# A change to a kernel

A Trainium2 kernel in raw Bass. Each change is traced through the code before it is run; then its result is given, and at the end why.

## The inputs

From the reference program:

~~~python
D_MODEL = 1024
BATCH = 1
SEQ = 512
DEPTH = 2
DEC_BATCH = 1
DEC_SEQ = 1024
PAST_LEN = 128
HEAD_DIM = 64
GRID_W = 64
Q_BLOCK = 128
ROT_DIM = HEAD_DIM // 4
ROPE_THETA = 500000.0
AXIAL_THETA = 10000.0
A_PATTERNS = ((128, 1), (512, 4), (2048, 16))
A_HEADS_PER_GROUP = 4
A_GROUPS = len(A_PATTERNS)
A_WIDTH = A_GROUPS * A_HEADS_PER_GROUP * HEAD_DIM
A_OUT = A_HEADS_PER_GROUP * HEAD_DIM
B_Q_HEADS = 12
B_KV_HEADS = 4
B_Q_WIDTH = B_Q_HEADS * HEAD_DIM
B_KV_WIDTH = B_KV_HEADS * HEAD_DIM
AB_IN = 3 * A_WIDTH + B_Q_WIDTH + 2 * B_KV_WIDTH
AB_OUT = A_OUT + B_Q_WIDTH
C_Q_HEADS = 16
C_KV_HEADS = 4
C_RADIUS = 128
C_Q_WIDTH = C_Q_HEADS * HEAD_DIM
C_KV_WIDTH = C_KV_HEADS * HEAD_DIM
C_IN = C_Q_WIDTH + 2 * C_KV_WIDTH
N_EXPERTS = 16
EXPERT_FF = 1024
CAPACITY_FACTOR = 2
N_EVEN = (DEPTH + 1) // 2
N_ODD = DEPTH // 2
NEG_INF = -1e30
EPS = 1e-6
kernel_name = "hybrid_dilated_axial_sink_ec_encoder"
_drawn_inputs = setup_inputs
def setup_inputs(seed: int = 0) -> dict:
    key = jax.random.key(seed)
    ks = jax.random.split(key, 20)
    f32 = jnp.float32
    def nrm(k, shape, scale):
        return jax.random.normal(k, shape, f32) * scale
    def gain(k, shape):
        return 1.0 + 0.05 * jax.random.normal(k, shape, f32)
    return {
        "x_prompt": nrm(ks[0], (BATCH, SEQ, D_MODEL), 1.0),
        "x_sample": nrm(ks[1], (DEC_BATCH, DEC_SEQ, D_MODEL), 1.0),
        "norm_mix": gain(ks[2], (DEPTH, D_MODEL)),
        "norm_ffn": gain(ks[3], (DEPTH, D_MODEL)),
        "w_in_ab": nrm(ks[4], (N_EVEN, D_MODEL, AB_IN), D_MODEL ** -0.5),
        "qn_a": gain(ks[5], (N_EVEN, A_GROUPS, HEAD_DIM)),
        "kn_a": gain(ks[6], (N_EVEN, A_GROUPS, HEAD_DIM)),
        "qn_b": gain(ks[7], (N_EVEN, HEAD_DIM)),
        "kn_b": gain(ks[8], (N_EVEN, HEAD_DIM)),
        "w_out_ab": nrm(ks[9], (N_EVEN, AB_OUT, D_MODEL), AB_OUT ** -0.5),
        "w_in_c": nrm(ks[10], (N_ODD, D_MODEL, C_IN), D_MODEL ** -0.5),
        "qn_c": gain(ks[11], (N_ODD, HEAD_DIM)),
        "kn_c": gain(ks[12], (N_ODD, HEAD_DIM)),
        "sink_c": nrm(ks[13], (N_ODD, C_Q_HEADS), 0.5),
        "w_out_c": nrm(ks[14], (N_ODD, C_Q_WIDTH, D_MODEL), C_Q_WIDTH ** -0.5),
        "w_router": nrm(ks[15], (DEPTH, D_MODEL, N_EXPERTS), D_MODEL ** -0.5),
        "w_gate": nrm(ks[16], (DEPTH, N_EXPERTS, D_MODEL, EXPERT_FF), D_MODEL ** -0.5),
        "w_up": nrm(ks[17], (DEPTH, N_EXPERTS, D_MODEL, EXPERT_FF), D_MODEL ** -0.5),
        "w_down": nrm(ks[18], (DEPTH, N_EXPERTS, EXPERT_FF, D_MODEL), EXPERT_FF ** -0.5),
    }
def setup_inputs(seed=0):
    import zlib
    import numpy as np
    out = dict(_drawn_inputs(seed))
    spreads = {}
    factors = {'norm_mix': 2.91,
     'qn_a': 5.127,
     'kn_a': 5.827,
     'qn_b': 5.88,
     'kn_b': 5.768,
     'qn_c': 5.93,
     'kn_c': 6.644,
     'sink_c': 8.0}
    for name, (base, spread) in spreads.items():
        noise = np.random.default_rng([zlib.crc32(name.encode()), seed]).standard_normal(out[name].shape)
        drawn = base * np.exp(spread * noise) if base else spread * noise
        out[name] = __import__('jax').numpy.asarray(drawn.astype(out[name].dtype))
    for name, factor in factors.items():
        out[name] = (out[name] * factor).astype(out[name].dtype)
    return out
~~~

## The kernel

This version passes the check below. Parts that the changes do not touch are left out, as marked.

~~~python
from contextlib import ExitStack
import numpy as np
import concourse.bass as bass
from concourse import mybir
F32 = mybir.dt.float32
F32R = mybir.dt.float32r
U32 = mybir.dt.uint32
ALU = mybir.AluOpType
ACT = mybir.ActivationFunctionType
AX = mybir.AxisListType
P = 128
SEQ, DEC_SEQ = 512, 1024
TOK = SEQ + DEC_SEQ
NT = TOK // P
PT = SEQ // P
D = 1024
KD = D // P
HD = 64
# ... lines 19 to 21 left out
NE, FF = 16, 1024
CAP_P, CAP_S = 2 * SEQ // NE, 2 * DEC_SEQ // NE
CAP = CAP_P + CAP_S
EPS = 1e-6
SCALE = HD ** -0.5
# ... lines 27 to 42 left out
    for kind in ("a1", "a4", "a16"):
# ... lines 44 to 59 left out
class Phase:
# ... lines 61 to 64 left out
    def sb(self, name, shape, dt=F32):
        return self.mem.enter_context(self.nc.sbuf_tensor(f"{name}_{self.state['n']}", shape, dt))
    def psum(self, name, shape):
        return self.mem.enter_context(self.nc.psum_tensor(f"{name}_{self.state['n']}", shape, F32))
    def sem(self, name):
        s = self.sems.enter_context(self.nc.semaphore(f"{name}_{self.state['n']}"))
        self.names.append(s)
        return s
    def pool_dma_sem(self, name):
        return self.state["kept"].enter_context(self.nc.semaphore(f"{name}_{self.state['n']}"))
# ... lines 75 to 82 left out
class Chain:
    def __init__(self, eng, sem, base=0):
        self.eng, self.sem, self.base, self.n = eng, sem, base, 0
    def link(self, ins):
        ins.then_inc(self.sem, 1)
        self.n += 1
        self.eng.wait_ge(self.sem, self.base + self.n)
# ... lines 90 to 92 left out
def spread(ap, axis, n):
    ap = ap.unsqueeze(axis)
    shape = list(ap.shape)
    shape[axis] = n
    return ap.broadcast_to(shape)
def exact3(eng, out, a, b, start, stop):
    (ah, al), (bh, bl) = a, b
    eng.matmul(out, ah, bh, start=start, stop=False)
    eng.matmul(out, ah, bl, start=False, stop=False)
    return eng.matmul(out, al, bh, start=False, stop=stop)
def pipeline(eng, stages, peel=0):
    deepest = max(lag for _, lag in stages)
    first = min(NT, (max(deepest + 2, peel) + 1) // 2 * 2)
    def step(s, par):
        for stage, lag in stages:
            if not isinstance(s, int) or 0 <= s - lag < NT:
# ... lines 109 to 111 left out
    if first < NT:
        with eng.Fori(first // 2, NT // 2) as i:
            for b in range(2):
                step(2 * i + b, b)
    for s in range(NT, NT + deepest):
# ... lines 117 to 122 left out
def norm_phase(nc, state, x_rows, gain, identity, hT):
    ph = Phase(nc, state)
    hTh, hTl = hT
# ... lines 126 to 134 left out
    pst = ph.psum("pst", [P, 2, KD, P])
# ... lines 136 to 141 left out
    def cols(n):
        return slice(n * P, (n + 1) * P) if isinstance(n, int) else bass.ds(n * P, P)
    with nc.Block() as block:
        @block.sync
        def _(sp):
# ... lines 147 to 155 left out
        def _(act):
            def square(n, b):
# ... lines 158 to 160 left out
                act.activation(sq[:, :], xb[:, b, :], ACT.Square, accum_out=ss[:, b:b + 1]).then_inc(squared, 1)
            def high(n, b):
                act.wait_ge(turned, n + 1)
                act.copy(hTh[:, :, cols(n)], pst[:, b]).then_inc(high_out, 1)
            pipeline(act, [(square, 0), (high, 1)])
        @block.gpsimd
        def _(pool):
            pool.memset(half[:, :], -0.5).then_inc(order, 1)
            pool.wait_ge(order, 1)
            def root(n, b):
                wait_alone(pool, squared, n + 1, tally)
                pool.tensor_scalar(ms[:, b:b + 1], ss[:, b:b + 1], 1.0 / D, EPS, ALU.mult, ALU.add).then_inc(order, 1)
# ... lines 173 to 177 left out
        def _(dve):
            dve.wait_ge(const_in, 32)
            def scale(n, b):
                dve.wait_ge(rstd_ready, n + 1)
                after(dve, turned, n - 1)
                dve.scalar_tensor_tensor(hb[:, b, :], xb[:, b, :], rstd[:, b:b + 1], gb[:, :],
                                         ALU.mult, ALU.mult).then_inc(h_ready, 1)
            def low(n, b):
                dve.wait_ge(high_out, n + 1)
                dve.tensor_tensor(hTl[:, :, cols(n)], pst[:, b], hTh[:, :, cols(n)].bitcast(F32),
                                  ALU.subtract).then_inc(low_out, 1)
            pipeline(dve, [(scale, 0), (low, 1)])
        @block.tensor
        def _(pe):
            pe.wait_ge(const_in, 32)
            def turn(n, b):
                pe.wait_ge(h_ready, n + 1)
                after(pe, low_out, n - 1)
                for k in range(KD):
                    ins = pe.transpose(pst[:, b, k, :], hb[:, b, k * P:(k + 1) * P], ident[:, :])
                ins.then_inc(turned, 1)
            pipeline(pe, [(turn, 0)])
    ph.close()
def token_tile(row, t, kind):
    g = t >= PT
    stride, first, n, u = STRIDES[kind][g], SEQ * g, (SEQ, DEC_SEQ)[g], t - PT * g
    r, part = divmod(u, n // stride // P)
    by = row[:, first:first + n].rearrange("p (i r) -> p r i", r=stride)
    return by[:, r, part * P:(part + 1) * P]
def segments(kind, nq):
    out = []
    for lo, hi, h in [(0, PT, h) for h in range(nq)] + [(PT, NT, h) for h in range(nq)]:
# ... lines 210 to 223 left out
def plan(kind, nq):
    units, segs = [], segments(kind, nq)
    while segs:
        n = 2 if len(segs) > 1 and segs[0][3] <= 4 and segs[1][3] <= 4 else 1
        take, segs = segs[:n], segs[n:]
        blocks = [(c, j) for c, s in enumerate(take) for j in range(s[3])]
        units.append((take, [blocks[k:k + BLK] for k in range(0, len(blocks), BLK)]))
    return units
def attention_phase(nc, state, name, steps, hT, identity, masks, table, sink=None):
    ph = Phase(nc, state)
    hTh, hTl = hT
# ... lines 235 to 239 left out
    NC = (nq + 2 * nkv) * HD
    KC = 512 if name == "b" else 3 * P
    W = 64 if name == "b" else 16
    S1, R1 = (2, 16) if name == "b" else (1, 8)
    raw_out = name == "a"
    OC = REC if raw_out else HD
    TC = (nq + 2 * nkv) * P
    plans = [plan(s["kind"], nq) for s in steps]
    AB = 1 if name == "b" else 0
    unit0, batch0, dv0, ac0 = [0], [0], [0], [0]
    for pl in plans:
        nb = sum(len(b) for _, b in pl)
        unit0.append(unit0[-1] + len(pl))
# ... lines 253 to 258 stand in the diff
    wl = ph.sb("wl", [P, KD, NC], F32R)
    gains = ph.sb("gains", [P, NS, nh * HD])
    rope = ph.sb("rope", [P, NS, NT, 2, W])
    ident = ph.sb("ident", [P, P])
    identr = ph.sb("identr", [P, P], F32R)
    half = ph.sb("half", [P, nh])
    sq = ph.sb("sq", [P, 2, nh * HD])
# ... lines 266 to 268 left out
    qn = ph.sb("qn", [P, 2, nh * HD])
    qx = ph.sb("qx", [P, 2, nh, W])
    qc = ph.sb("qc", [P, nh, W])
    QS = ph.sb("QS", [P, 2, nq, 2, HD], F32R)
    KS = ph.sb("KS", [P, 2, nkv, 2, 2, HD], F32R)
    qT = ph.sb("qT", [P, nq, TOK], F32R)
    kT = ph.sb("kT", [P, nkv, 2, TOK], F32R)
# ... lines 276 to 285 stand in the diff
        maskf = prob[:, :, :].rearrange("p a b -> p (a b)")[:, 0:MW]
        maskr = ph.sb("maskr", [P, MW], F32R)
    if sink is not None:
# ... lines 289 to 296 stand in the diff
    psP = ph.psum("psP", [P, 2, 512])
    const_in, w_in = ph.sem("const_in"), ph.sem("w_in")
    w_split, consts_ready = ph.sem("w_split"), ph.sem("consts_ready")
    projected, squared, v_out = ph.sem("projected"), ph.sem("squared"), ph.sem("v_out")
    summed, rstd_ready, normed = ph.sem("summed"), ph.sem("rstd_ready"), ph.sem("normed")
    rotated, split, turned = ph.sem("rotated"), ph.sem("split"), ph.sem("turned")
    q_out, k_out = ph.sem("q_out"), ph.sem("k_out")
    scored, max_ready, exp_done = ph.sem("scored"), ph.sem("max_ready"), ph.sem("exp_done")
    p_turned, pT_dve, pT_act = ph.sem("p_turned"), ph.sem("pT_dve"), ph.sem("pT_act")
    pv_done, o_done = ph.sem("pv_done"), ph.sem("o_done")
# ... lines 307 to 309 left out
    store0 = [16 * sum(st["stores"] for st in steps[:s]) for s in range(NS + 1)]
    ST = store0[NS]
    NCONST = 2 + NS + (masks is not None) + (sink is not None)
    with nc.Block() as block:
        @block.sync
        def _(sp):
# ... lines 316 to 318 left out
            for s, st in enumerate(steps):
                sp.dma_start(gains[:, s, :], st["gain"]).then_inc(const_in, 16)
            if masks is not None:
                sp.dma_start(maskf, masks).then_inc(const_in, 16)
            if sink is not None:
                sp.dma_start(sinks[:, :], sink).then_inc(const_in, 16)
            with sp.Fori(0, turns) as g:
                for s, st in enumerate(steps):
                    for q in range(WQ):
                        sp.wait_ge(w_split, (g * NS + s) * WQ + q + 1)
                        sp.dma_start(wraw[:, :, :], st["w"][g].rearrange("p (q k c) -> q p k c", q=WQ, c=NC)[q])\
# ... lines 330 to 332 left out
        def _(pool):
            pool.sem_inc(w_split, 1)
            chain = Chain(pool, pool_order)
            PER = (NT * 2 + WQ) * NS
            pool.memset(half[:, :], -0.5).then_inc(half_ready, 1)
            pool.wait_ge(half_ready, 1)
            with pool.Fori(0, turns) as g:
                chain.base, chain.n = g * PER, 0
                for s, st in enumerate(steps):
                    wait_alone(pool, projected, g * TT + s * NT + 1, tally)
                    for q in range(WQ):
                        ks = slice(q * KD // WQ, (q + 1) * KD // WQ)
                        wait_alone(pool, w_in, 16 * ((g * NS + s) * WQ + q) + 16, tally)
                        chain.link(pool.tensor_copy(wh[:, ks, :], wraw[:, :, :]))
                        pool.tensor_tensor(wl[:, ks, :], wraw[:, :, :], wh[:, ks, :].bitcast(F32),
# ... lines 348 to 350 left out
                    for t in range(NT):
                        b, n = t % 2, g * TT + s * NT + t
                        wait_alone(pool, summed, n + 1, tally)
                        chain.link(pool.tensor_scalar(ms[:, b, :], ss[:, b, :], 1.0 / HD, EPS, ALU.mult, ALU.add))
                        pool.tensor_tensor(rstd[:, b, :], ms[:, b, :], half[:, :], ALU.pow).then_inc(rstd_ready, 1)
                        wait_alone(pool, normed, n + 1, tally)
                        chain.link(pool.tensor_tensor(qn[:, b, :], qn[:, b, :], gains[:, s, :], ALU.mult))
                        x = qn[:, b, :].rearrange("p (h c) -> p h c", c=HD)
                        sn = rope[:, s, t, 1, :]
                        for a in range(S1):
                            for f in range(2):
                                c0, c1 = (2 * a + f) * R1, (2 * a + 1 - f) * R1
                                ins = pool.tensor_tensor(qx[:, b, :, c0:c0 + R1], x[:, :, c1:c1 + R1],
                                                         spread(sn[:, c0:c0 + R1], 1, nh), ALU.mult)
                        ins.then_inc(rotated, 1)
                assert chain.n == PER
        @block.scalar
        def _(act):
            act.sem_inc(exp_done, 1)
# ... lines 370 to 379 stand in the diff
                            act.wait_ge(projected, n + 2)
                            if t >= 2:
                                act.wait_ge(summed, n - 1)
                            act.activation(sq[:, b, :], psP[:, b, 0:nh * HD], ACT.Square).then_inc(squared, 1)
# ... lines 384 to 420 stand in the diff
        @block.vector
        def _(dve):
            dve.sem_inc(o_done, 1)
            dve.wait_ge(const_in, 16 * NCONST)
            if masks is not None:
                dve.tensor_copy(maskr[:, :], maskf).then_inc(consts_ready, 1)
            dve.tensor_copy(identr[:, :], ident[:, :]).then_inc(consts_ready, 1)
            chain = Chain(dve, dve_order)
            PER = sum(NT * 3 + len(pl) * (1 + (not raw_out) + (sink is not None)) for pl in plans)
            with dve.Fori(0, turns) as g:
                chain.base, chain.n = g * PER, 0
                if sink is not None:
                    dve.wait_ge(exp_done, g * UT + 1)
                    dve.tensor_copy(sinkg[:, :], sinks[:, bass.ds(g * nq, nq)]).then_inc(sink_ready, 1)
                    dve.wait_ge(sink_ready, 2 * g + 1)
# ... lines 436 to 445 stand in the diff
                            dve.wait_ge(squared, n + 1)
                            dve.tensor_reduce(ss[:, b, :], sq[:, b, :].rearrange("p (h c) -> p h c", c=HD),
# ... lines 448 to 453 stand in the diff
                            x = qn[:, a, :].rearrange("p (h c) -> p h c", c=HD)
                            chain.link(dve.tensor_tensor(qc[:, :, :], x[:, :, 0:W],
                                                         spread(rope[:, s, tt, 0, :], 1, nh), ALU.mult))
                            chain.link(dve.tensor_tensor(x[:, :, 0:W], qc[:, :, :], qx[:, a, :, :], ALU.add))
                            if tt >= 2:
                                dve.wait_ge(turned, n - 2)
                            xk = spread(x[:, nq:nh, :], 2, 2)
                            dve.tensor_copy(QS[:, a, :, 0, :], x[:, 0:nq, :])
                            chain.link(dve.tensor_copy(KS[:, a, :, 0, :, :], xk))
                            dve.tensor_tensor(QS[:, a, :, 1, :], x[:, 0:nq, :], QS[:, a, :, 0, :].bitcast(F32), ALU.subtract)
                            dve.tensor_tensor(KS[:, a, :, 1, :, :], xk, KS[:, a, :, 0, :, :].bitcast(F32),
                                              ALU.subtract).then_inc(split, 1)
                        if t < NT:
                            dve.wait_ge(rstd_ready, n + 1)
                            dve.wait_ge(v_out, n + 1)
# ... lines 469 to 501 stand in the diff
                                        dve.wait_ge(pv_done, g * BT + batch0[s] + m - 2)
# ... lines 503 to 532 stand in the diff
            pe.sem_inc(projected, 1)
            pe.wait_ge(consts_ready, 1 + (masks is not None))
            with pe.Fori(0, turns) as g:
                for s, st in enumerate(steps):
                    pe.wait_ge(w_split, (g * NS + s + 1) * WQ + 1)
                    def turn(n, t):
                        b = t % 2
                        pe.wait_ge(split, n + 1)
                        if t:
                            pe.wait_ge(q_out, n)
                            pe.wait_ge(k_out, n)
                        for h in range(nq):
                            pe.transpose(psQ[:, h * P:(h + 1) * P],
                                         QS[:, b, h, :, :].rearrange("p a c -> p (a c)").bitcast(F32), ident[:, :])
                        for h in range(nkv):
                            for a in range(2):
                                c = (nq + 2 * h + a) * P
# ... lines 550 to 569 stand in the diff
                            pe.wait_ge(exp_done, ub + u)
                        need = [max(max(x[1], x[2] + x[3] - 1) for x in y[0]) for y in pl[:u + 1]]
                        if u == 0 or need[u] > max(need[:u]):
                            pe.wait_ge(q_out, g * TT + s * NT + need[u] + 1)
                            pe.wait_ge(k_out, g * TT + s * NT + need[u] + 1)
                        for c, (h, t, k0, nk, mask) in enumerate(pl[u][0]):
                            for w0 in range(0, nk * P, 512):
                                w = min(512, nk * P - w0)
                                out = psS[:, u % 2, c * 512 + w0:c * 512 + w0 + w]
                                q = qT[:, h, t * P:(t + 1) * P]
                                ks = slice(k0 * P + w0, k0 * P + w0 + w)
                                kv = min(h, nkv - 1)
                                pe.matmul(out, q, kT[:, kv, 0, ks], start=True, stop=False)
                                ins = pe.matmul(out, q, kT[:, kv, 1, ks], start=False, stop=mask is None)
                                if mask is not None:
                                    ins = pe.matmul(out, identr[:, :], maskr[:, mask:mask + w], start=False, stop=True)
                        ins.then_inc(scored, 1)
                    def copied(m):
                        if m % 2 == AB:
                            pe.wait_ge(pT_act, g * AT + ac0[s] + m // 2 + 1)
                        else:
                            pe.wait_ge(pT_dve, g * DT + dv0[s] + m // 2 + 1)
                    def weigh(u, m, blocks):
                        copied(m)
                        for q, (c, j) in enumerate(blocks):
                            h, t, k0, nk, mask = pl[u][0][c]
                            if c == 0 and j == 0 and u >= 2:
                                pe.wait_ge(o_done, ub + u)
# ... lines 598 to 605 stand in the diff
                            for x in range(max(0, m - 2), m):
                                copied(x)
                            turn(g * TT + s * NT + NT - 1, NT - 1)
# ... lines 609 to 615 stand in the diff
                                copied(m - 2)
                            for q, (c, j) in enumerate(blocks):
                                ins = pe.transpose(psT[:, m % 2, q * P:(q + 1) * P],
                                                   prob[:, u % 2, c * KC + j * P:c * KC + (j + 1) * P], ident[:, :])
                            ins.then_inc(p_turned, 1)
                            if late:
                                weigh(*late)
                            late = (u, m, blocks)
# ... lines 624 to 626 left out
def output_phase(nc, state, o_parts, arec, w_out, x_rows, gain, w_router, identity, y_rows, h_rows, aff):
    ph = Phase(nc, state)
    wraw = ph.sb("wraw", [P, 2, KD // WQ, D])
    wh = ph.sb("wh", [P, KD, D], F32R)
    wl = ph.sb("wl", [P, KD, D], F32R)
    wr = ph.sb("wr", [P, KD, NE])
# ... lines 633 to 640 left out
    oTh = ph.sb("oTh", [P, 2, KD, P], F32R)
    oTl = ph.sb("oTl", [P, 2, KD, P], F32R)
    hT = ph.sb("hT", [P, KD, P])
# ... lines 644 to 646 left out
    if arec is not None:
# ... lines 648 to 652 left out
    ps_t = ph.psum("ps_t", [P, KD, P])
    ps_y = ph.psum("ps_y", [P, D])
    ps_h = ph.psum("ps_h", [P, KD, P])
# ... lines 656 to 669 left out
    ME = arec is not None
    OIN = len(o_parts) + ME
    MERGE = 6
    tiles = lambda rows: rows.rearrange("(t p) d -> t p d", p=P)
    with nc.Block() as block:
        @block.sync
        def _(sp):
# ... lines 677 to 699 left out
            for b in range(2):
                sp.wait_ge(y_st[b], 16 * NT // 2)
                sp.wait_ge(h_st[b], 16 * NT // 2)
        @block.gpsimd
        def _(pool):
            chain = Chain(pool, pool_order)
            chain.link(pool.memset(half[:, :], -0.5))
            for q in range(WQ):
                ks = slice(q * KD // WQ, (q + 1) * KD // WQ)
                pool.wait_ge(w_in[q % 2], 16 * (q // 2) + 16)
                chain.link(pool.tensor_copy(wh[:, ks, :], wraw[:, q % 2]))
                pool.tensor_tensor(wl[:, ks, :], wraw[:, q % 2], wh[:, ks, :].bitcast(F32), ALU.subtract).then_inc(w_split, 1)
            def root(n, b):
                wait_alone(pool, squared, n + 1, tally)
                pool.tensor_scalar(ms[:, :], ss[:, :], 1.0 / D, EPS, ALU.mult, ALU.add).then_inc(pool_order, 1)
# ... lines 715 to 718 left out
        def _(act):
            def merge(n, b):
                act.wait_ge(merge_max, n + 1)
                act.activation(re[:, :, :], rw[:, :, :], ACT.Exp).then_inc(merge_exp, 1)
            def o_high(n, b):
                act.wait_ge(turned, n + 1)
                after(act, multiplied, n - 1)
                act.copy(oTh[:, b], ps_t[:, :, :]).then_inc(oh_out, 1)
            def affinity(n, b):
                act.wait_ge(lmax_ready, n + 1)
                act.activation(le[:, :], ps_l[:, 0:NE], ACT.Exp, bias=lmax[:, :], scale=1.0,
                               accum_out=lsum[:, :]).then_inc(lexp, 1)
            def square(n, b):
                act.wait_ge(y_ready, n + 1)
                after(act, squared, n)
                act.activation(sq[:, :], yb[:, b, :], ACT.Square, accum_out=ss[:, :]).then_inc(squared, 1)
            def h_out(n, b):
                act.wait_ge(h_turned, n + 1)
                after(act, routed, n)
                act.copy(hT[:, :, :], ps_h[:, :, :]).then_inc(hT_out, 1)
            pipeline(act, [(merge, 0)] * ME + [(o_high, 1), (affinity, 4), (square, 2), (h_out, 3)])
        @block.vector
        def _(dve):
# ... lines 742 to 745 left out
            def merge(n, b):
                chain = Chain(dve, merge_order, n * MERGE)
                dve.wait_ge(o_in[b], OIN * dma_turn(n, b))
                nb, dn = (rec[:, b, :, :, HD + x].rearrange("p s j -> p j s") for x in range(2))
                chain.link(dve.tensor_reduce(nmin[:, :], nb, AX.X, ALU.min))
                dve.tensor_tensor(rw[:, :, :], spread(nmin[:, :], 2, 3), nb, ALU.subtract).then_inc(merge_max, 1)
                dve.wait_ge(merge_exp, n + 1)
                chain.link(dve.tensor_tensor(rd[:, :, :], re[:, :, :], dn, ALU.mult))
                chain.link(dve.tensor_reduce(rs[:, :], rd[:, :, :], AX.X, ALU.add))
                chain.link(dve.reciprocal(ri[:, :], rs[:, :]))
                chain.link(dve.tensor_tensor(rn[:, :, :], re[:, :, :], spread(ri[:, :], 2, 3), ALU.mult))
                chain.link(dve.tensor_tensor(rp[:, :, :, :], rec[:, b, :, :, 0:HD].rearrange("p s j c -> p j s c"), spread(rn[:, :, :], 3, HD), ALU.mult))
                dve.tensor_reduce(ob[:, b, 0:A_OUT].rearrange("p (j c) -> p j c", j=4),
                                  rp[:, :, :, :].rearrange("p j s c -> p j c s"), AX.X, ALU.add).then_inc(merged, 1)
# ... lines 760 to 762 left out
            def affinity(n, b):
                dve.wait_ge(routed, n + 1)
                dve.tensor_reduce(lmax[:, :], ps_l[:, 0:NE], AX.X, ALU.max, negate=True).then_inc(lmax_ready, 1)
                dve.wait_ge(lexp, n + 1)
                dve.reciprocal(lrec[:, :], lsum[:, :]).then_inc(recip_order, 1)
                dve.wait_ge(recip_order, n + 1)
                after(dve, a_turned, n)
                dve.tensor_scalar(la[:, :], le[:, :], lrec[:, :], None, ALU.mult).then_inc(aff_ready, 1)
# ... lines 771 to 774 left out
            def add(n, b):
# ... lines 776 to 778 left out
                dve.tensor_tensor(yb[:, b, :], ps_y[:, :], xb[:, b, :], ALU.add).then_inc(y_ready, 1)
            def scale(n, b):
                dve.wait_ge(rstd_ready, n + 1)
                after(dve, h_st[b], dma_turn(n - 2, b) if not isinstance(n, int) or n >= 2 else 0)
                dve.scalar_tensor_tensor(hb[:, b, :], yb[:, b, :], rstd[:, :], gb[:, :], ALU.mult, ALU.mult)\
# ... lines 784 to 787 left out
        def _(pe):
            pe.wait_ge(const_in, 48)
            def turn_o(n, b):
# ... lines 791 to 795 left out
                for k in range(KD):
                    ins = pe.transpose(ps_t[:, k, :], ob[:, b, k * P:(k + 1) * P], ident[:, :])
                ins.then_inc(turned, 1)
            def multiply(n, b):
# ... lines 800 to 803 left out
                for c in range(2):
                    for k in range(KD):
                        cs = slice(c * 512, c * 512 + 512)
                        ins = exact3(pe, ps_y[:, cs], (oTh[:, b, k, :], oTl[:, b, k, :]), (wh[:, k, cs], wl[:, k, cs]),
                                     k == 0, k == KD - 1)
                ins.then_inc(multiplied, 1)
            def turn_h(n, b):
                pe.wait_ge(h_ready, n + 1)
                after(pe, hT_out, n)
                for k in range(KD):
                    ins = pe.transpose(ps_h[:, k, :], hb[:, b, k * P:(k + 1) * P], ident[:, :])
                ins.then_inc(h_turned, 1)
            def route(n, b):
                pe.wait_ge(hT_out, n + 1)
                after(pe, lexp, n)
                for k in range(KD):
                    ins = pe.matmul(ps_l[:, 0:NE], hT[:, k, :], wr[:, k, :], start=(k == 0), stop=(k == KD - 1))
                ins.then_inc(routed, 1)
# ... lines 822 to 827 left out
def topk_phase(nc, state, aff, identity, idx, gate):
    ph = Phase(nc, state)
# ... lines 830 to 835 left out
    R = 32 + NE
    with nc.Block() as block:
        @block.sync
        def _(sp):
# ... lines 840 to 842 left out
        def _(dve):
            chain = Chain(dve, order)
# ... lines 845 to 852 left out
            dve.tensor_scalar(atf[32:R, :], at[32:R, :], float(SEQ), None, ALU.add).then_inc(ready, 1)
# ... lines 854 to 857 left out
        def _(pe):
# ... lines 859 to 863 left out
RAW, SPL, LOOK, FC = 6, 4, 3, 256
def expert_phase(nc, state, w_gate, w_up, w_down, identity, idx, gate, h_rows, y_rows):
    ph = Phase(nc, state)
# ... lines 867 to 872 left out
    wh = ph.sb("wh", [P, SPL, KD, FC], F32R)
    wl = ph.sb("wl", [P, SPL, KD, FC], F32R)
# ... lines 875 to 907 left out
    with nc.Block() as block:
        @block.sync
        def _(sp):
# ... lines 911 to 919 left out
        def _(pool):
# ... lines 921 to 930 left out
            def add(e):
# ... lines 932 to 935 left out
                pool.indirect_dma_start(y_rows, bass.IndirectOffsetOnAxis(ap=put_s[:, 0:1], axis=0), cs[:, :], None,
                                        compute_op=ALU.add).then_inc(s_added, 16)
                pool.indirect_dma_start(y_rows, bass.IndirectOffsetOnAxis(ap=put_p[:, 0:1], axis=0), cp[:, :], None,
                                        compute_op=ALU.add).then_inc(p_added, 16)
# ... lines 940 to 951 left out
        def _(act):
            def high(e, j):
# ... lines 954 to 956 left out
                act.copy(wh[:, j % SPL], raw[:, j % RAW]).then_inc(w_high, 1)
            def x_out(e, batches=range(XB)):
                for n in batches:
                    act.wait_ge(x_turned, e * XB + n + 1)
                    act.copy(x_slices(0, n), x_psum(n)).then_inc(x_high, 1)
            def expert(e, last):
                act.activation(dummy[:, :], gate[:, 0:1], ACT.Silu)
                for j, (kind, c) in enumerate(chunks):
# ... lines 965 to 973 left out
                    act.copy(second[:, j % 2], column_half(ps, 1)).then_inc(second_out, 1)
                    if kind == "d" and c == 0 and not last:
                        x_out(e + 1, [XB - 1])
                    if kind == "u":
                        act.wait_ge(hid_done, e * NCH + c + 1)
                        act.copy(hT[:, FB * c:FB * c + FB, 0, :], hid[:, c % 2]).then_inc(h_high, 1)
# ... lines 980 to 988 left out
        def _(dve):
# ... lines 990 to 998 left out
            def scale(e, c):
# ... lines 1000 to 1004 left out
                dve.tensor_scalar(cp[:, c * FC:(c + 1) * FC], ps_t[0:CAP_P, s, FC:2 * FC],
                                  gate[0:CAP_P, bass.ds(e, 1)], None, ALU.mult).then_inc(scaled, 1)
            def expert(e, last):
                for j, (kind, c) in enumerate(chunks):
# ... lines 1009 to 1016 left out
                    dve.tensor_tensor(total, column_half(ps, 0), second[:, j % 2], ALU.add).then_inc(summed, 1)
                    if kind == "u":
                        dve.wait_ge(summed, e * N + j + 3)
                        dve.wait_ge(silu_done, e * NCH + c + 1)
                        dve.tensor_tensor(hid[:, c % 2], sg[:, c % 2], us[:, :, :], ALU.mult).then_inc(hid_done, 1)
# ... lines 1022 to 1042 left out
        def _(pe):
            def turn_x(e, batches=range(XB)):
# ... lines 1045 to 1047 left out
                for n in batches:
                    if n == 2:
                        wait_alone(pe, x_low, e * XB + 1, tally)
                    for k in range(8 if n == 2 else 4):
                        kk = 4 * n + k if n < 2 else k
                        w, rows, src = (P, P, xs) if n < 2 else (CAP_P, CAP_P, xp)
                        ins = pe.transpose(ps_t[:, n % 2, k * w:(k + 1) * w], src[:, kk * P:(kk + 1) * P],
                                           ident[0:rows, 0:rows])
                    ins.then_inc(x_turned, 1)
            def turn_y(e, c):
# ... lines 1058 to 1065 left out
                for f in range(FB):
                    ins = pe.transpose(ps_t[0:CAP_P, s, FC + f * P:FC + (f + 1) * P], yT[:, c % 2, f, CAP_S:CAP], ident[:, :])
                ins.then_inc(y_turned, 1)
            last_ = [False]
            def expert(e, last):
                last_[0] = last
                pe.wait_ge(x_low, e * XB + XB)
                for j, (kind, c) in enumerate(chunks):
# ... lines 1074 to 1077 left out
                    for f in range(FB):
                        for k in range(KD):
# ... lines 1080 to 1089 left out
                            else:
                                high()
                                ins = both(start=False, stop=True)
                    ins.then_inc(used, 1)
# ... lines 1094 to 1108 left out
def encoder(nc, a, stop=99):
# ... lines 1110 to 1130 left out
    with ExitStack() as ctx:
# ... lines 1132 to 1134 left out
        def moe(layer, o_parts, rec, w_out, x_in):
            with nc.sbuf_tensor(f"aff{layer}", [32 + NE, DEC_SEQ], F32) as aff:
# ... lines 1137 to 1142 left out
        with nc.sbuf_tensor("hTh", [P, KD, TOK], F32R) as hTh, nc.sbuf_tensor("hTl", [P, KD, TOK], F32R) as hTl:
# ... lines 1144 to 1154 left out
        with nc.sbuf_tensor("hTh1", [P, KD, TOK], F32R) as hTh, nc.sbuf_tensor("hTl1", [P, KD, TOK], F32R) as hTl:
# ... lines 1156 to 1199 left out
~~~

## The check

Each version is built for the chip and then run in the instruction-level simulator with its race detector on. The run must end, and the outputs must be finite and agree with the reference within bounds. A version can fail by a data race, a semaphore race, a deadlock, NaN or inf, wrong values, a read of memory that it has not written, or a refusal by the build. The simulator fills memory that was never written with NaN and refuses most reads of bytes that still belong to an earlier tile.

## Change 1, to the kernel above

~~~diff
--- before.py
+++ after.py
@@ -253,6 +253,7 @@
         batch0.append(batch0[-1] + nb)
         ac0.append(ac0[-1] + (nb + 1 - AB) // 2)
         dv0.append(dv0[-1] + (nb + AB) // 2)
+    EARLY = [NT - 2, NT]
     UT, BT, DT, AT, TT = unit0[-1], batch0[-1], dv0[-1], ac0[-1], NT * NS
     wraw = ph.sb("wraw", [P, KD // WQ, NC])
     wh = ph.sb("wh", [P, KD, NC], F32R)
@@ -276,10 +277,10 @@
     V = ph.sb("V", [P, NT, nkv * HD])
     prob = ph.sb("prob", [P, 2, 2 * KC])
     pT = ph.sb("pT", [P, 3, BLK * P])
-    nmax = ph.sb("nmax", [P, 3, 2])
-    nbias = ph.sb("nbias", [P, 3, 2])
-    den = ph.sb("den", [P, 3, 2])
-    rden = ph.sb("rden", [P, 3, 2])
+    nmax = ph.sb("nmax", [P, 4, 2])
+    nbias = ph.sb("nbias", [P, 4, 2])
+    den = ph.sb("den", [P, 4, 2])
+    rden = ph.sb("rden", [P, 4, 2])
     osb = ph.sb("osb", [P, NT, nq, OC])
     if masks is not None:
         MW = masks.shape[1]
@@ -289,8 +290,8 @@
         sinks = ph.sb("sinks", [P, 16])
         sinkg = ph.sb("sinkg", [P, nq])
         nsink = ph.sb("nsink", [P, nq])
-        esink = ph.sb("esink", [P, 3, 2])
-        den2 = ph.sb("den2", [P, 3, 2])
+        esink = ph.sb("esink", [P, 4, 2])
+        den2 = ph.sb("den2", [P, 4, 2])
     psS = ph.psum("psS", [P, 2, 1024])
     psT = ph.psum("psT", [P, 2, 512])
     psQ = psT[:, :, :].rearrange("p a b -> p (a b)")
@@ -370,10 +371,28 @@
             act.sem_inc(stored, 16)
             with act.Fori(0, turns) as g:
                 for s, st in enumerate(steps):
+                    pl, ub = plans[s], g * UT + unit0[s]
                     def q_evict(n, t):
                         act.wait_ge(turned, n + 1)
                         act.copy(qT[:, :, t * P:(t + 1) * P], psQ[:, 0:nq * P].rearrange("p (h c) -> p h c", h=nq))\
                            .then_inc(q_out, 1)
+                    def exponentials(u):
+                        segs, _ = pl[u]
+                        act.wait_ge(max_ready, ub + u + 1)
+                        if u >= 2:
+                            act.wait_ge(p_turned, g * BT + batch0[s] + sum(len(x[1]) for x in pl[:u - 1]))
+                        if u >= 4:
+                            act.wait_ge(o_done, ub + u - 2)
+                        for c, (h, t, k0, nk, mask) in enumerate(segs):
+                            ins = act.activation(prob[:, u % 2, c * KC:c * KC + nk * P],
+                                                 psS[:, u % 2, c * 512:c * 512 + nk * P], ACT.Exp,
+                                                 bias=nbias[:, u % 4, c:c + 1], scale=SCALE,
+                                                 accum_out=den[:, u % 4, c:c + 1])
+                        if sink is not None:
+                            ns, h = len(segs), segs[0][0]
+                            ins = act.activation(esink[:, u % 4, 0:ns], nbias[:, u % 4, 0:ns], ACT.Exp,
+                                                 bias=sinkg[:, h:h + 1], scale=1.0)
+                        ins.then_inc(exp_done, 1)
                     for t in range(NT + 1):
                         b, n = t % 2, g * TT + s * NT + t
                         if t < NT:
@@ -384,37 +403,22 @@
                             act.copy(V[:, t, :], psP[:, b, nh * HD:NC]).then_inc(v_out, 1)
                         if t >= 2:
                             q_evict(n - 2, t - 2)
-                    pl, ub = plans[s], g * UT + unit0[s]
+                        if t in EARLY:
+                            exponentials(EARLY.index(t))
                     m = 0
-                    for u in range(len(pl) + 1):
+                    for u in range(2, len(pl) + 2):
+                        for blocks in pl[u - 2][1]:
+                            if m % 2 == AB:
+                                act.wait_ge(p_turned, g * BT + batch0[s] + m + 1)
+                                if m >= 3:
+                                    act.wait_ge(pv_done, g * BT + batch0[s] + m - 2)
+                                w = len(blocks) * P
+                                act.copy(pT[:, m % 3, 0:w], psT[:, m % 2, 0:w]).then_inc(pT_act, 1)
+                            m += 1
+                        if u == 2:
+                            q_evict(g * TT + s * NT + NT - 1, NT - 1)
                         if u < len(pl):
-                            segs, _ = pl[u]
-                            act.wait_ge(max_ready, ub + u + 1)
-                            if u >= 2:
-                                act.wait_ge(p_turned, g * BT + batch0[s] + sum(len(x[1]) for x in pl[:u - 1]))
-                            if u >= 3:
-                                act.wait_ge(o_done, ub + u - 1)
-                            for c, (h, t, k0, nk, mask) in enumerate(segs):
-                                ins = act.activation(prob[:, u % 2, c * KC:c * KC + nk * P],
-                                                     psS[:, u % 2, c * 512:c * 512 + nk * P], ACT.Exp,
-                                                     bias=nbias[:, u % 3, c:c + 1], scale=SCALE,
-                                                     accum_out=den[:, u % 3, c:c + 1])
-                            if sink is not None:
-                                ns, h = len(segs), segs[0][0]
-                                ins = act.activation(esink[:, u % 3, 0:ns], nbias[:, u % 3, 0:ns], ACT.Exp,
-                                                     bias=sinkg[:, h:h + 1], scale=1.0)
-                            ins.then_inc(exp_done, 1)
-                        if u >= 1:
-                            for blocks in pl[u - 1][1]:
-                                if m % 2 == AB:
-                                    act.wait_ge(p_turned, g * BT + batch0[s] + m + 1)
-                                    if m >= 3:
-                                        act.wait_ge(pv_done, g * BT + batch0[s] + m - 2)
-                                    w = len(blocks) * P
-                                    act.copy(pT[:, m % 3, 0:w], psT[:, m % 2, 0:w]).then_inc(pT_act, 1)
-                                m += 1
-                        if u == 1:
-                            q_evict(g * TT + s * NT + NT - 1, NT - 1)
+                            exponentials(u)
                     act.wait_ge(o_done, ub + len(pl) + 1)
                     for dst, src in st["out"](g, osb[:, :, :, :].rearrange("p t h c -> p t (h c)")):
                         act.dma_start(dst, src).then_inc(stored, 16)
@@ -436,10 +440,53 @@
                     dve.tensor_scalar(nsink[:, :], sinkg[:, :], -1.0, None, ALU.mult).then_inc(sink_ready, 1)
                     dve.wait_ge(sink_ready, 2 * g + 2)
                 for s, st in enumerate(steps):
+                    pl, ub = plans[s], g * UT + unit0[s]
                     def k_evict(n, t):
                         dve.wait_ge(q_out, n + 1)
                         dve.tensor_copy(kT[:, :, :, t * P:(t + 1) * P].rearrange("p h a c -> p (h a) c"),
                                         psQ[:, nq * P:TC].rearrange("p (h c) -> p h c", c=P)).then_inc(k_out, 1)
+                    def maximum(u):
+                        segs, _ = pl[u]
+                        dve.wait_ge(scored, ub + u + 1)
+                        widths = [x[3] * P for x in segs]
+                        if len(segs) == 2 and widths[0] == widths[1]:
+                            ins = dve.tensor_reduce(nmax[:, u % 4, 0:2],
+                                              psS[:, u % 2, :].rearrange("p (c k) -> p c k", c=2)[:, :, 0:widths[0]],
+                                              AX.X, ALU.max, negate=True)
+                        else:
+                            for c, w in enumerate(widths):
+                                ins = dve.tensor_reduce(nmax[:, u % 4, c:c + 1], psS[:, u % 2, c * 512:c * 512 + w],
+                                                  AX.X, ALU.max, negate=True)
+                        chain.link(ins)
+                        ns = len(segs)
+                        if sink is None:
+                            dve.tensor_scalar(nbias[:, u % 4, 0:ns], nmax[:, u % 4, 0:ns], SCALE, None,
+                                              ALU.mult).then_inc(max_ready, 1)
+                        else:
+                            h = segs[0][0]
+                            dve.tensor_scalar(nbias[:, u % 4, 0:ns], nmax[:, u % 4, 0:ns], SCALE,
+                                              nsink[:, h:h + 1], ALU.mult, ALU.min).then_inc(max_ready, 1)
+                    def output(v):
+                        segs, r = pl[v][0], v % 4
+                        ns = len(segs)
+                        dve.wait_ge(exp_done, ub + v + 2)
+                        dd = den
+                        if sink is not None:
+                            chain.link(dve.tensor_tensor(den2[:, r, 0:ns], den[:, r, 0:ns], esink[:, r, 0:ns], ALU.add))
+                            dd = den2
+                        if not raw_out:
+                            chain.link(dve.reciprocal(rden[:, r, 0:ns], dd[:, r, 0:ns]))
+                        dve.wait_ge(pv_done, g * BT + batch0[s] + sum(len(x[1]) for x in pl[:v + 1]))
+                        h, t = segs[0][0], segs[0][1]
+                        ts = slice(t, t + ns)
+                        o = psP[:, v % 2, 0:ns * HD].rearrange("p (n c) -> p n c", c=HD)
+                        if raw_out:
+                            dve.tensor_copy(osb[:, ts, h, 0:HD], o)
+                            dve.tensor_copy(osb[:, ts, h, HD], nbias[:, r, 0:ns])
+                            ins = dve.tensor_copy(osb[:, ts, h, HD + 1], den[:, r, 0:ns])
+                        else:
+                            ins = dve.tensor_tensor(osb[:, ts, h, :], o, spread(rden[:, r, 0:ns], 2, HD), ALU.mult)
+                        ins.then_inc(o_done, 1)
                     for t in range(NT + 1):
                         b, n = t % 2, g * TT + s * NT + t
                         if t < NT:
@@ -448,6 +495,8 @@
                                               AX.X, ALU.add).then_inc(summed, 1)
                         if t >= 2:
                             k_evict(n - 2, t - 2)
+                        if t == EARLY[1]:
+                            maximum(1)
                         if 1 <= t <= NT:
                             a, tt = 1 - b, t - 1
                             dve.wait_ge(rotated, n)
@@ -469,33 +518,15 @@
                             dve.tensor_tensor(qn[:, b, :].rearrange("p (h c) -> p h c", c=HD),
                                               psP[:, b, 0:nh * HD].rearrange("p (h c) -> p h c", c=HD),
                                               spread(rstd[:, b, :], 2, HD), ALU.mult).then_inc(normed, 1)
-                    pl, ub = plans[s], g * UT + unit0[s]
+                        if t == EARLY[0]:
+                            maximum(0)
                     dve.wait_ge(stored, ST * g + store0[s] + 16)
                     m = 0
-                    for u in range(len(pl) + 2):
+                    for u in range(2, len(pl) + 3):
                         if u < len(pl):
-                            segs, _ = pl[u]
-                            dve.wait_ge(scored, ub + u + 1)
-                            widths = [x[3] * P for x in segs]
-                            if len(segs) == 2 and widths[0] == widths[1]:
-                                ins = dve.tensor_reduce(nmax[:, u % 3, 0:2],
-                                                  psS[:, u % 2, :].rearrange("p (c k) -> p c k", c=2)[:, :, 0:widths[0]],
-                                                  AX.X, ALU.max, negate=True)
-                            else:
-                                for c, w in enumerate(widths):
-                                    ins = dve.tensor_reduce(nmax[:, u % 3, c:c + 1], psS[:, u % 2, c * 512:c * 512 + w],
-                                                      AX.X, ALU.max, negate=True)
-                            chain.link(ins)
-                            ns = len(segs)
-                            if sink is None:
-                                dve.tensor_scalar(nbias[:, u % 3, 0:ns], nmax[:, u % 3, 0:ns], SCALE, None,
-                                                  ALU.mult).then_inc(max_ready, 1)
-                            else:
-                                h = segs[0][0]
-                                dve.tensor_scalar(nbias[:, u % 3, 0:ns], nmax[:, u % 3, 0:ns], SCALE,
-                                                  nsink[:, h:h + 1], ALU.mult, ALU.min).then_inc(max_ready, 1)
-                        if 1 <= u <= len(pl):
-                            for blocks in pl[u - 1][1]:
+                            maximum(u)
+                        if u < len(pl) + 2:
+                            for blocks in pl[u - 2][1]:
                                 if m % 2 != AB:
                                     dve.wait_ge(p_turned, g * BT + batch0[s] + m + 1)
                                     if m >= 3:
@@ -503,30 +534,10 @@
                                     w = len(blocks) * P
                                     dve.tensor_copy(pT[:, m % 3, 0:w], psT[:, m % 2, 0:w]).then_inc(pT_dve, 1)
                                 m += 1
-                        if u == 1:
+                        if u == 2:
                             k_evict(g * TT + s * NT + NT - 1, NT - 1)
-                        if u >= 2:
-                            v = u - 2
-                            segs, r = pl[v][0], v % 3
-                            ns = len(segs)
-                            dve.wait_ge(exp_done, ub + v + 2)
-                            dd = den
-                            if sink is not None:
-                                chain.link(dve.tensor_tensor(den2[:, r, 0:ns], den[:, r, 0:ns], esink[:, r, 0:ns], ALU.add))
-                                dd = den2
-                            if not raw_out:
-                                chain.link(dve.reciprocal(rden[:, r, 0:ns], dd[:, r, 0:ns]))
-                            dve.wait_ge(pv_done, g * BT + batch0[s] + sum(len(x[1]) for x in pl[:v + 1]))
-                            h, t = segs[0][0], segs[0][1]
-                            ts = slice(t, t + ns)
-                            o = psP[:, v % 2, 0:ns * HD].rearrange("p (n c) -> p n c", c=HD)
-                            if raw_out:
-                                dve.tensor_copy(osb[:, ts, h, 0:HD], o)
-                                dve.tensor_copy(osb[:, ts, h, HD], nbias[:, r, 0:ns])
-                                ins = dve.tensor_copy(osb[:, ts, h, HD + 1], den[:, r, 0:ns])
-                            else:
-                                ins = dve.tensor_tensor(osb[:, ts, h, :], o, spread(rden[:, r, 0:ns], 2, HD), ALU.mult)
-                            ins.then_inc(o_done, 1)
+                        if u >= 3:
+                            output(u - 3)
                 assert chain.n == PER, (chain.n, PER)
         @block.tensor
         def _(pe):
@@ -550,20 +561,6 @@
                                 ins = pe.transpose(psQ[:, c:c + P],
                                                    KS[:, b, h, a, :, :].rearrange("p a c -> p (a c)").bitcast(F32), ident[:, :])
                         ins.then_inc(turned, 1)
-                    for t in range(NT + 1):
-                        b, n = t % 2, g * TT + s * NT + t
-                        if t < NT:
-                            if t < 2:
-                                pe.wait_ge(o_done, g * UT + unit0[s] + t)
-                            else:
-                                pe.wait_ge(normed, n - 1)
-                            for k in range(KD):
-                                ins = exact3(pe, psP[:, b, 0:NC],
-                                             (token_tile(hTh[:, k, :], t, st["kind"]), token_tile(hTl[:, k, :], t, st["kind"])),
-                                             (wh[:, k, :], wl[:, k, :]), k == 0, k == KD - 1)
-                            ins.then_inc(projected, 1)
-                        if t >= 2:
-                            turn(n - 2, t - 2)
                     pl, ub, bb = plans[s], g * UT + unit0[s], g * BT + batch0[s]
                     def scores(u):
                         if u >= 2:
@@ -598,8 +595,25 @@
                             ins = pe.matmul(psP[:, u % 2, c * HD:(c + 1) * HD], pT[:, m % 3, q * P:(q + 1) * P],
                                             V[:, k0 + j, min(h, nkv - 1) * HD:(min(h, nkv - 1) + 1) * HD], start=(j == 0), stop=(j == nk - 1))
                         ins.then_inc(pv_done, 1)
-                    scores(0)
-                    scores(1)
+                    for t in range(NT + 1):
+                        b, n = t % 2, g * TT + s * NT + t
+                        if t == EARLY[0] + 1:
+                            scores(0)
+                        if t == EARLY[1]:
+                            scores(1)
+                            scores(2)
+                        if t < NT:
+                            if t < 2:
+                                pe.wait_ge(o_done, g * UT + unit0[s] + t)
+                            else:
+                                pe.wait_ge(normed, n - 1)
+                            for k in range(KD):
+                                ins = exact3(pe, psP[:, b, 0:NC],
+                                             (token_tile(hTh[:, k, :], t, st["kind"]), token_tile(hTl[:, k, :], t, st["kind"])),
+                                             (wh[:, k, :], wl[:, k, :]), k == 0, k == KD - 1)
+                            ins.then_inc(projected, 1)
+                        if t >= 2:
+                            turn(n - 2, t - 2)
                     m, late = 0, None
                     for u, (segs, batches) in enumerate(pl):
                         if u == 1:
@@ -609,7 +623,7 @@
                             pe.wait_ge(q_out, g * TT + s * NT + NT)
                             pe.wait_ge(k_out, g * TT + s * NT + NT)
                         pe.wait_ge(exp_done, ub + u + 2)
-                        if u + 2 < len(pl):
+                        if 2 < u + 2 < len(pl):
                             scores(u + 2)
                         for blocks in batches:
                             if m >= 2:
~~~

### Trace

1. Hunks in order.
- `EARLY = [NT - 2, NT]` = [10, 12].
- `nmax`, `nbias`, `den`, `rden` go from 3 slots to 4.
- `esink`, `den2` go from 3 slots to 4.
- ScalarE: `exponentials(u)` is factored out. Units 0 and 1 run at t = 10 and 12; the `o_done` wait becomes `ub + u - 2` from u = 4.
- ScalarE unit loop: runs from u = 2. It copies `pl[u - 2]`, does the last `q_evict` at u = 2, then `exponentials(u)`.
- VectorE: `maximum` and `output` are factored out.
- VectorE: `maximum(1)` runs at t = 12, after `k_evict`.
- VectorE: `maximum(0)` runs at the end of t = 10. The unit loop starts at 2, with `output(u - 3)`.
- TensorE: the projection loop moves below the definitions. `scores(0)` comes at t = 11, `scores(1)` and `scores(2)` at t = 12 before `turn(10)`.
- TensorE: the guard becomes `2 < u + 2 < len(pl)`.

2. Space and names. Six small buffers each gain one slot of 2 fp32, 8 bytes per partition, so at most 48 bytes. The total cannot be formed from the printed lines, and the growth is tiny. `pl` and `ub` are now assigned before the closures on all three engines. On TensorE the projection loop does not use a name before its definition. Operands are the same instructions as before with `% 4`.

3. Are four slots reused safely? `o_done` starts at 1, so after `output(v)` it is ub + v + 2. ScalarE at u = 4 waits for ub + 2, which is `output(0)`, the last reader of `den` slot 0. VectorE's `maximum(4)` rewrites `nbias` slot 0. Before it, iteration 3 ran `output(0)`, whose `dve.wait_ge(exp_done, ub + v + 2)` proves exponentials 0 finished reading. Between steps, ScalarE closes with `act.wait_ge(o_done, ub + len(pl) + 1)`. Reuse is ordered.

4. Counts. `maximum` runs for 0, 1, then 2..len-1, one chain link each. `output` runs for u = 3..len+2, so v = 0..len-1. The sum matches `PER`, and the assertion holds. ScalarE copies `pl[0]`..`pl[len-1]` for u = 2..len+1, and VectorE does the same under `u < len(pl) + 2`.

5. Can the early part deadlock? TensorE at t = 10 ends with `turn(8)`, needing `split` of tile 8, which VectorE makes at t = 9. At t = 11 it runs `scores(0)`. Unit 0 is in the first prompt head, whose tiles are 0..3, while q and k tiles up to 7 have already been evicted. VectorE's `maximum(0)` then passes, and so does ScalarE's `exponentials(0)`. At t = 12 `scores(2)` waits `exp_done` at ub + 2, met by exponentials 0. `turn(10)` needs `split` of tile 10, which VectorE makes at t = 11. No cycle.

6. Does the steady part deadlock? TensorE at u = 1 calls `copied(x)` for unit 0's batches. ScalarE reaches those as its first act at u = 2. VectorE first needs `maximum(2)`, met because `scores(2)` was issued early. For a middle unit, say u = 5, `weigh` of its first batch needs `output(3)`. VectorE does that at iteration 6, after `maximum(6)` (scores issued by TensorE at u = 4) and copies of unit 4 (transposed before). `weigh` of that batch also needs a copy of unit 5, at iteration 7, after `maximum(7)`, whose scores precede unit 5's transposes. At the end the `u < len(pl)` guards drop the scores and maxima. No cycle here either.

7. `psS` and `prob` written early. `scores(0)` writes `psS[:, 0]`, last read by the previous step's exponentials, which TensorE awaited at `pe.wait_ge(exp_done, ub + u + 2)` on its last units. `prob[:, 0]` was last read by the previous step's transposes, covered by ScalarE's closing `o_done` wait. In the first step the mask staged in `prob` is copied by VectorE before `consts_ready`, on which TensorE waits before any score. Ordered.

8. `psT` and `psQ`: these are one memory, `psQ = psT[:, :, :].rearrange(...)`. `turn(10)` at t = 12 writes it. Its readers are ScalarE's `q_evict(n - 2, t - 2)` at t = 12 and VectorE's `k_evict`. What does TensorE issue next? The projection loop ends, and u = 0 starts with m = 0. The question is which wait separates unit 0's transposes into `psT[:, 0]` from the reading of tile 10.

9. Candidates on TensorE between `turn(10)` and `pe.transpose(psT[:, m % 2, q * P:(q + 1) * P], ...)`:
- `pe.wait_ge(q_out, ... + NT)` and the `k_out` one are indented under `if u == 1`, so they are skipped at u = 0.
- `pe.wait_ge(exp_done, ub + u + 2)` = ub + 2 is executed.
- `copied(m - 2)` is under `m >= 2`, so m = 0 and m = 1 skip it.
- The waits inside `turn(10)` are `split` at n + 1, which counts no eviction, and `q_out` and `k_out` at n, covering tile 9 only.

10. Does `exp_done` ≥ ub + 2 cover tile 10's evictions? Formerly `exponentials(0)` stood after the whole ScalarE t loop, hence after `q_evict` of tile 10, and `maximum(0)` stood after `k_evict` of tile 10 on VectorE. So that wait covered both readers. Now `exponentials(0)` runs at ScalarE's t = 10, before `q_evict` of tile 10 is even issued, and `maximum(0)` at VectorE's t = 10 likewise. Moreover `scores(2)` already waited for the same value ub + 2 before `turn(10)`. At u = 0 the wait passes at once.

11. Consequence for s = 0, g = 0: `turn(10)` fills `psQ[:, 0:nq * P]` and the k columns up to `TC`. TensorE then immediately transposes `prob[:, 0]` into `psT[:, 0]`, starting at column 0, exactly tile 10's q columns. ScalarE only begins `act.copy(qT..., psQ[:, 0:nq * P]...)` once `turned` arrives. Nothing orders this read before the TensorE write. The Trainium skill's PSUM page says that two engines on one bank and quadrant at once is a `PSUM_COLLISION`, with wrong data read. TensorE's own issue order does not hold it back for ScalarE.

12. Could a later wait rescue it? `scores(1)` and `scores(2)` precede `turn(10)`, and their `q_out` need concerns low tiles. The added guard removes only `scores(2)` from u = 0, and `weigh` comes after the second batch's transposes. No printed line between the two writes orders the evictions, and all lines of that stretch are printed.

13. Forecast: the slot rotation, counts and progress hold. The fault is the lost implied order between tile 10's `q_evict`/`k_evict` and unit 0's transposes in `psT`. It arises in every step and is met in the first one, before any output can be compared. A data race report on `psT`/`psQ` is expected.

Verdict before the run: it fails with a data race (chance of passing: 4 in 100).

### Result

The version failed with a data race.

~~~text
PsumBankConflict: PSUM bank conflict (core 0): Activation READ(psT_2) and the earlier PE WRITE(psT_2) both use PSUM bank 4, partitions 0-31, and nothing orders them: the earlier instruction is PE instruction #455 and engine Activation is only synchronized with PE instructions through #451.
Prior Instruction I-2636 :  PE Matmult out=[dt.float32@psT_2_set+384:[[1024, 128], [1, 128]]] in=[dt.float32@ident_2_set:[[128, 128], [1, 128]], dt.float32@prob_2_set+384:[[2048, 128], [1, 128]]] start_tensor_calc=True stop_tensor_calc=True is_transpose=True tile_size=(128, 128) tile_position=(0, 0)  update:S[p_turned_2]++1
Current Instruction I-791 : ACT TensorCopy wait:S[turned_2]>=R[Activation_tmp_759] out=[dt.float32r@qT_2_set+1280:[[4608, 128], [1536, 3], [1, 128]]] in=[dt.float32@psT_2_set:[[1024, 128], [1, 384]]]  update:S[q_out_2]++1
~~~

## Trying a fix

Step 11 found it. `qT_2_set+1280` is tile 10, read from `psT_2` by Activation after `turned_2`; PE #455 is unit 0's transpose of `prob_2_set+384` into `psT_2_set+384`, beyond the synchronized #451. TensorE needs waits for both evictions of tile 10, counted `NT - 1`, before batch 0.

~~~diff
--- before.py
+++ after.py
@@ -615,4 +615,6 @@
                         if t >= 2:
                             turn(n - 2, t - 2)
+                    pe.wait_ge(q_out, g * TT + s * NT + NT - 1)
+                    pe.wait_ge(k_out, g * TT + s * NT + NT - 1)
                     m, late = 0, None
                     for u, (segs, batches) in enumerate(pl):
~~~

Both readers of tile 10 now finish before unit 0 overwrites `psT`. ScalarE evicts it before `exponentials(1)` and VectorE before `maximum(1)`, so neither needs a later TensorE instruction and no cycle appears. Tile 11 keeps its waits at `u == 1`. The new waits change no increment or buffer. Unit 0's `weigh` into `psP` is still behind `split` and the copies. The remaining risk is a second race hidden by the first, in lines left out. Chance of passing: 88 in 100.

The patched version passed the check.

The run confirms that waiting for both evictions of tile 10 clears the race and that nothing hidden behind it fails the check; the patched version was not run on a chip. The patch cures the fault with needed order only: it holds back unit 0's transposes until tile 10 is out of `psQ`, and keeps the early scores, maxima and exponentials. The try says that TensorE needs both waits, but by the printed code the one on `k_out` is enough: `k_evict` first waits for `q_out` at `n + 1`, so its count for tile 10 implies ScalarE's copy of that tile. The wait on `q_out` adds no order; a version without it was not run. The printed code shows no other place to mend.

## Why change 1 failed

A view and its base are one memory, so a new write into `psT` needs an order after every reader of `psQ` in the bank and quadrant it writes. Before the change the wait on `exp_done` at ub + 2 gave that order by position alone: `exponentials(0)` stood after `q_evict` of tile 10, and `maximum(0)`, which it needs, stood after `k_evict`. The count stayed the same while its meaning changed.

A chip would be harmed (not run): the Trainium skill's PSUM page gives a collision error with wrong reads for two engines in one bank and quadrant, and the code can overwrite tile 10's q and k before they are copied.

The trace in hindsight. Steps 8 to 11 decided it, and they hold. Step 11 named the transpose into column 0 and ScalarE's copy; the message names the one at column 384, against the same copy in the same bank. The pass of the patched version supports the slot, count and deadlock findings of steps 3 to 7, for the simulator only. Step 13's claim that every step has the race was not run: the message shows one phase, whose row of 2048 in `prob` means KC = 512, so `name == "b"`.

To carry over. When a stage is moved earlier in an engine's program, list what each wait on its semaphore used to cover by program order. Check above all the readers of a PSUM view that shares banks with the next writer.
